# A change to a kernel

A Trainium2 kernel in raw Bass. Each change is traced through the code before it is run; then its result is given, and at the end why.

## The inputs

From the reference program:

~~~python
D_MODEL = 1024
BATCH = 1
SEQ = 512
DEPTH = 2
GRID_W = 64
CTX_LEN = 256
EPS = 1e-6
N_BRANCH = 4
BR_W = 512
CONV_K = 31
RET_HEADS = 4
RET_DIM = BR_W // RET_HEADS
MLSTM_HEADS = 4
MLSTM_DIM = BR_W // MLSTM_HEADS
MLSTM_CONV_K = 3
MLSTM_GATES = 4 * MLSTM_HEADS
ATTN_HEADS = 8
ATTN_KV_HEADS = 2
ATTN_DIM = BR_W // ATTN_HEADS
WINDOW = 128
BLOCK = 128
CHUNK = 128
ROPE_BASE = 10000.0
NEG_INIT = -1e30
PEER_HEADS = 8
PEER_KEYS = 128
PEER_EXPERTS = PEER_KEYS * PEER_KEYS
PEER_QDIM = 256
PEER_TOPK = 16
PEER_TOKENS = 128
CONV_IN = 2 * BR_W
RET_IN = 4 * BR_W
MLSTM_IN = 4 * BR_W + MLSTM_GATES
ATTN_IN = ATTN_HEADS * ATTN_DIM + 2 * ATTN_KV_HEADS * ATTN_DIM
GATE_IN = N_BRANCH * D_MODEL
IN_SPLITS = (CONV_IN, RET_IN, MLSTM_IN, ATTN_IN, GATE_IN)
P_IN = CONV_IN + RET_IN + MLSTM_IN + ATTN_IN + GATE_IN
kernel_name = "hybrid_gated_dit_peer_block"
~~~

The reference program's inputs, by name, type and shape:

~~~text
x: float32 [1, 512, 1024]
c: float32 [1, 1024]
ctx: float32 [1, 256, 1024]
c_ctx: float32 [1024]
mod_w: float32 [2, 1024, 6144]
mod_b: float32 [2, 6144]
norm1_g: float32 [2, 1024]
norm2_g: float32 [2, 1024]
w_in: float32 [2, 1024, 10000]
conv_w: float32 [2, 31, 512]
conv_b: float32 [2, 512]
conv_ln_g: float32 [2, 512]
conv_ln_b: float32 [2, 512]
ret_decay: float32 [2, 2, 4]
mlstm_conv_w: float32 [2, 3, 1024]
mlstm_conv_b: float32 [2, 1024]
mlstm_gate_b: float32 [2, 4, 4]
attn_sink: float32 [2, 8]
w_branch: float32 [2, 4, 512, 1024]
w_out: float32 [2, 1024, 1024]
peer_wq: float32 [2, 1024, 2048]
peer_keys: float32 [2, 2, 128, 128]
peer_u: float32 [2, 16384, 1024]
peer_v: float32 [2, 16384, 1024]
final_g: float32 [1024]
~~~

## The kernel

This version passes the check below. Parts that the changes do not touch are left out, as marked.

~~~python
from contextlib import ExitStack
from typing import NamedTuple
import numpy as np
import concourse.bass as bass
from concourse import mybir
P = 128
D = 1024
KD = D // P
CTX, LAT = 256, 512
TOK = CTX + LAT
NB = TOK // P
CB = CTX // P
# ... lines 13 to 19 left out
EPS = 1e-6
NEG = -1e30
HEADS, TOPK, KEYS = 8, 16, 128
EXPERTS = KEYS * KEYS
SLOTS = HEADS * TOPK
FINAL_AFTER = SLOTS + SLOTS // 4
# ... lines 26 to 44 left out
BANKS = 5
# ... lines 46 to 85 left out
PC0, PL0, PL1 = Call("peer0", 0, 0, (0, 1)), Call("peer1", 0, 2, (2, 3, 4, 5)), Call("peer2", 1, 6, (2, 3, 4, 5))
CALLS = {"c0": PC0, "l0": PL0, "l1": PL1}
def gather_tables():
# ... lines 89 to 94 stand in the diff
            elif it == last + 1:
                u_ring, v_ring = (), range(8 if call is PC0 else 14)
# ... lines 97 to 100 left out
            for n in range(SLOTS):
                for kind, ring, i, step in (("u", u_ring, it, "dot"), ("v", v_ring, it - 1, "v_summed")):
                    if call.first <= i <= last:
                        x = ring[n % len(ring)] if len(ring) in (4, 8, 14) else ring[((it - call.first - 1) * SLOTS + n) % 6]
                        buffer[kind, i, n], before[kind, i, n] = x, reader.get(x)
                        reader[x] = (step, i, n)
    return buffer, before
# ... lines 108 to 113 stand in the diff
    def put(name, a):
        nonlocal at
        a = np.broadcast_to(np.asarray(a, np.float32), (P, a.shape[-1]))
        CONST[name] = (at, a.shape[-1])
        parts.append(a)
        at += a.shape[-1]
# ... lines 120 to 125 left out
        first = (d % (2 * nf)) < nf
# ... lines 127 to 137 left out
    put("behind", np.maximum(i[:, None] - i[None], 0))
    put("maskprev", np.where(i[None] >= i[:, None], 0.0, NEG))
# ... lines 140 to 146 stand in the diff
    put("colup", (i * 1.0)[:, None])
    return np.concatenate(parts, axis=1)
# ... lines 149 to 176 left out
    def sem(self, name):
        if name not in self.sems:
            self.sems[name] = self.ctx.enter_context(self.nc.semaphore(name))
            self.count[name] = 0
        return self.sems[name]
    def done(self, ins, sem, step=None, by=1):
# ... lines 183 to 187 left out
    def at(self, *step):
        sem, value = self.known[step] if self.known else ("first_building", 1)
        return self.sem(sem), value
    def mark(self, step, sem):
        self.sem(sem)
        self.marks[step] = (sem, self.count[sem])
# ... lines 194 to 215 left out
def first(g, n):
    for _ in range(n):
        yield next(g)
def units(p):
    nb, rotated = p.n // P, 1 if p.t0 else 0
    return dict(ret=12 + nb + 4 * rotated, scan=2 * nb + 4, mls=13 + nb, rows=2 + ROWS_LATER + nb, attn_in=9 + nb + 5 * rotated,
                attn_mix=4 * nb + 2, merge=36)
def query_units(p, f):
    order = []
# ... lines 225 to 232 left out
def late_units(p):
    part, taps = iter([(x, e) for x in merge_parts(p, 0)[0] for e in range(2)]), iter([("taps", h, x) for h in range(2) for x in range(8)])
# ... lines 235 to 238 left out
    order = [("conv", "conv_g", 0), ("conv", "conv_a", 0)] + merged(1) + some(2)
    order += [("conv", "conv_g", 1)] + some(2) + [("conv", "conv_a", 1)] + some(2)
    for _ in range(5):
# ... lines 242 to 256 left out
def build(nc, ins, out, known):
    ctx = ExitStack()
# ... lines 259 to 265 stand in the diff
            a = arena[:, top[0]:top[0] + n]
# ... lines 267 to 269 left out
        banks = [ctx.enter_context(nc.psum_tensor(f"bank{i}", [P, 512], F32)) for i in range(8)]
        CT, PR, SM = take(NCONST), take(NPAR), take(640)
        WR = take(RING * KD * W)
        HT = take(KD * LAT)
        LATER = arena[:, top[0]:top[0] + LATER_RING * MOD_K * COLS * W]
        WSP = take(SLOTS * 32)
        SCO = take(NSCORE)
        GAP, YP, XS = take(W), take(D), take(D)
        RT = take(3336)
        H2R = take(2 * D)
        GR = take(8 * D)
        low0, low1 = top[0] - (SLOTS * 32 + NSCORE + W + 2 * D + 3336 + 10 * D), top[0]
        MA = take(SIZE - top[0])
        MAN = MA.shape[1]
        WRr = WR.rearrange("p (r n) -> p r n", r=RING)
        def const(name):
            at, n = CONST[name]
            return CT[:, at:at + n]
# ... lines 288 to 301 left out
        SSQ, RSQ, RSB = small(NB), small(NB), small(NB)
# ... lines 303 to 311 left out
        ident = const("ident")
        def rows4(a, b):
            return a.rearrange("p (b t) -> p b t", b=b)
        def lay(base, *sizes):
            got, x = [], base
            for n in sizes:
                got.append(MA[:, x:x + n])
                x += n
            assert x <= MAN, (x, MAN)
            return got
# ... lines 322 to 429 left out
        H2T = HT.rearrange("p (k f t) -> p k f t", k=KD, f=2)[:, :, 0, :]
# ... lines 431 to 441 left out
        def peer_work(call):
# ... lines 443 to 447 left out
            gt, dots, ac, w_, iu, it, sv, si, sif, cand, cand2, cv, ci, cf, i1, i2, ce, cs = got
            extra = MA[:, MAN - 6 * D:MAN]
            row = [GR[:, x * D:(x + 1) * D] for x in range(8)] + [extra[:, x * D:(x + 1) * D] for x in range(6)]
            return dict(dots=dots, act=ac, w=w_, ws=WSP.rearrange("p (g x) -> p g x", g=4),
                        idxu=[iu.bitcast(U32)[:, x * SLOTS:(x + 1) * SLOTS] for x in range(2)],
                        idxt=[it.bitcast(U32)[:, x * SLOTS:(x + 1) * SLOTS] for x in range(IDX_RING)],
                        gate=[gt[:, x * SLOTS:(x + 1) * SLOTS] for x in range(2)],
                        row=row, h2=[H2R[:, 0:D], H2R[:, D:]],
                        oh=rows4(SCO, SLOTS), s2=[cand2[:, 0:KEYS], cand2[:, KEYS:]],
                        sv=rows4(sv, 16), si=si.bitcast(U32), si3=rows4(si.bitcast(U32), 16), siff=sif,
# ... lines 458 to 463 stand in the diff
        def w_view(a, k):
# ... lines 465 to 483 left out
        def whole(src, k=KD):
# ... lines 485 to 491 left out
        LATER_PLAN = [("mod", l, g, half) for l, g in MOD_LATER for half in range(KD // MOD_K)]
# ... lines 493 to 560 left out
            def finish(self):
                if self.stg is not None:
                    fl.mark(("end", self.name, self.stg), self.sem)
                self.stg = None
            def stage(self, s):
                self.finish()
                self.part(s[1])
                n = STAGES.index(s)
                self.stg = s
                for other in ENG if n else ():
                    self.eng.wait_ge(*at("end", other, STAGES[n - 1]))
            def step(self, *step):
                fl.count[self.sem] += 1
                if step:
                    fl.marks[step] = (self.sem, fl.count[self.sem])
                return fl.sem(self.sem), 1
            def latest(self, but=0):
                return fl.sem(self.sem), fl.count[self.sem] - but
        def side_by_side(win, main, side, steps, share, costs=None):
# ... lines 580 to 592 left out
        last_in, taken = {}, {"next": 0, "banks": BANKS, **{r: 0 for r in BESIDE}}
# ... lines 594 to 596 left out
        def _(eng):
# ... lines 598 to 600 left out
            def turn(dst, src, eye):
                return nc.tensor.transpose(dst, src, eye)
# ... lines 603 to 679 left out
                fl.mark(("full", ("mod", l, g)), th.sem)
# ... lines 681 to 871 left out
                def turned(c):
                    b = bank(("myT", pn, h, c))
                    eng.wait_ge(*at("myn", pn, h, c))
                    for x in range(2):
                        i = turn(b[:, x * P:(x + 1) * P], M["y"][:, c, x * P:(x + 1) * P], ident)
                    i.then_inc(*mn.step("full", ("myT", pn, h, c)))
# ... lines 878 to 976 left out
                    fl.mark(("full", ("as", pn, t, f, 0)), mn.sem)
# ... lines 978 to 1005 left out
                def values(t, f):
                    kb, _ = key_blocks(t)
                    b = bank(("ay", pn, t, f), ring)
                    eng.wait_ge(*at("apt", pn, t, f))
                    for y, j in enumerate(kb):
                        for g in range(AKV):
                            i = mm(b[g * AD:(g + 1) * AD, 0:P], A["V"][:, j, g * AD:(g + 1) * AD], A["PT"][:, g, y, :],
                                   start=(y == 0), stop=(y == len(kb) - 1), tile_position=(0, g * AD))
                    i.then_inc(*mn.step("full", ("ay", pn, t, f)))
# ... lines 1015 to 1129 left out
            def turned(th, name, src, ready, at_col):
                eng.wait_ge(*at(*ready))
                it = name[1]
                if it > 0:
                    eng.wait_ge(*at("read", (name[0], it - 1)))
                nc.tensor.transpose(banks[5][:, at_col:at_col + P], src, ident).then_inc(*th.step("full", name))
            def peer(call):
                G = peer_work(call)
                def v_sum(it, n):
                    g, m = divmod(n, 32)
                    if n == 0:
                        eng.wait_ge(*at("spread", it))
# ... lines 1142 to 1147 left out
                               start=(m == 0), stop=(m == 31), tile_position=(0, 32 * j))
                    i.then_inc(*pr.step("v_summed", it, n))
# ... lines 1150 to 1156 stand in the diff
                        if n == 40 and it == call.first:
                            turned(pr, ("idxT", it), G["i2"], ("experts", it), 0)
                        if n == (HEADS - 1) * TOPK + 4 and it + 1 <= last:
                            turned(pr, ("idxT", it + 1), G["i2"], ("experts", it + 1), 0)
# ... lines 1161 to 1167 stand in the diff
            def normed(p):
# ... lines 1169 to 1242 left out
        def _(eng):
# ... lines 1244 to 1251 left out
                v.tensor_tensor(raw, b[:, 0:p.n], const(sin), ALU.mult).then_inc(*mn.step("read", (tag + "_rot", p.name, m)))
# ... lines 1253 to 1419 left out
                    v.tensor_tensor(y[:, m, :], y[:, m, :], b[:, 0:p.n], ALU.subtract).then_inc(*mn.step("read", ("conv", "mean", pn)))
# ... lines 1421 to 1531 left out
                        fl.mark(("read", ("rB", pn, h, c)), mn.sem)
# ... lines 1533 to 1562 left out
                v.tensor_scalar(F_[0:64, :], b[64:128, 0:p.n], GB[64:128, 1:2], None, ALU.add).then_inc(*mn.step("read", ("mgate", pn)))
# ... lines 1564 to 1711 left out
                            fl.mark(("read", ("mAB", pn, h, d, c, x)), mn.sem)
# ... lines 1713 to 1807 left out
                    v.tensor_reduce(MX[:, c], A["S"][:, x % 2, :, 0:n + 1], AX, ALU.max).then_inc(*mn.step())
# ... lines 1809 to 1833 left out
                            v.scalar_tensor_tensor(acc, g, 1.0, b[:, :], ALU.add, ALU.mult).then_inc(*mn.step("read", ("branch", pn, f, j, i_, q)))
                        else:
                            v.scalar_tensor_tensor(g, g, 1.0, b[:, :], ALU.add, ALU.mult).then_inc(*mn.step("read", ("branch", pn, f, j, i_, q)))
# ... lines 1837 to 1865 left out
                        v.tensor_tensor(xj, xj, tmp, ALU.add).then_inc(*mn.step("added", pn, t))
# ... lines 1867 to 1876 left out
                    v.tensor_tensor(in_pieces(H2[:, x % 2, :]), in_pieces(H2[:, x % 2, :]), SH2, ALU.add).then_inc(*mn.step("h2", pn, t))
# ... lines 1878 to 1923 left out
            def centre(r, G, it):
                v.tensor_tensor(G["ce"], G["cv"], G["cv"][:, :, 0:1].to_broadcast([P, HEADS, TOPK]), ALU.subtract)\
                    .then_inc(*r.step("centred", it))
                v.tensor_copy(G["siff"], G["si"]).then_inc(*r.step())
                eng.wait_ge(*r.latest())
            def pick_keys(r, G, x):
# ... lines 1930 to 1932 left out
                eng.wait_ge(*r.latest())
# ... lines 1934 to 1940 stand in the diff
                    o = OH[:, h * TOPK:(h + 1) * TOPK, :]
                    v.tensor_tensor(o, o, pick, ALU.mult).then_inc(*r.step())
                eng.wait_ge(*r.latest())
                v.tensor_reduce(G["i1" if x == 0 else "i2"], OH, AX, ALU.add).then_inc(*r.step())
                eng.wait_ge(*r.latest())
            def experts(r, G, l, it):
                v.scalar_tensor_tensor(G["i2"], G["i1"], float(KEYS), G["i2"], ALU.mult, ALU.add).then_inc(*r.step())
                eng.wait_ge(*r.latest())
                v.tensor_scalar(G["i2"], G["i2"], float(l * EXPERTS), None, ALU.add).then_inc(*r.step("experts", it))
                eng.wait_ge(*r.latest())
                v.tensor_copy(G["idxu"][it % 2], G["i2"]).then_inc(*r.step("idxu", it))
            def turned_indices(r, G, it):
# ... lines 1953 to 1965 stand in the diff
                mn.stage((f"query{f}", p.name))
# ... lines 1967 to 1981 left out
            def peer(call):
# ... lines 1983 to 1985 left out
                def weigh(it, h):
                    hs = slice(h * TOPK, (h + 1) * TOPK)
                    eng.wait_ge(*at("gelu", it, h))
                    if h == 0 and it > 0:
                        eng.wait_ge(*at("full", ("wT", it - 1)))
                    v.tensor_tensor(G["w"][:, hs], G["gate"][it % 2][:, hs], G["act"][:, hs], ALU.mult)\
                        .then_inc(*pr.step("weighed", it, h))
# ... lines 1993 to 2039 left out
                for s in range(ROUTE):
# ... lines 2041 to 2046 left out
                        experts(pr, G, l, first)
                    if s == ROUTE - 1:
# ... lines 2049 to 2065 stand in the diff
                                    weigh(it, h - 1)
                                if it == first:
# ... lines 2068 to 2070 left out
                                if n == SLOTS - 1:
                                    weigh(it, HEADS - 1)
# ... lines 2073 to 2079 stand in the diff
            def normed(p):
                if woven(p):
# ... lines 2082 to 2131 left out
            pr.part("peer2")
            for _ in rest(L1):
# ... lines 2134 to 2157 stand in the diff
            act = nc.scalar.activation
            def dma(dst, src, sem, step=None):
                fl.done(eng.dma_start(dst, src), sem, step, by=16)
# ... lines 2161 to 2248 left out
                                fl.mark(("read", (tag, pn, 2 * h + m, part)), mn.sem)
# ... lines 2250 to 2266 left out
                                fl.mark(("read", (tag, pn, 2 * h + m)), mn.sem)
# ... lines 2268 to 2287 left out
                fl.mark(("read", ("conv", "var", pn)), mn.sem)
# ... lines 2289 to 2317 left out
                            fl.mark(("read", (tag, pn, c)), mn.sem)
# ... lines 2319 to 2328 left out
                        fl.mark(("read", ("rg", pn, 2 * h + m)), mn.sem)
# ... lines 2330 to 2352 left out
                        fl.mark(("read", ("rS", pn, h, c)), mn.sem)
# ... lines 2354 to 2370 left out
                        fl.mark(("read", ("rA", pn, h, c)), mn.sem)
# ... lines 2372 to 2380 left out
                        fl.mark(("read", ("ryT", pn, h, c)), mn.sem)
# ... lines 2382 to 2413 left out
                    fl.mark(("read", (tag, pn, c)), mn.sem)
                def gated(tag, m):
                    dst = M["K"][:, m, :] if tag == "mk" else YS(p, 2)[:, 2 * h + m, :]
                    eng.wait_ge(*at("mconv", pn, tag, h, m))
                    act(dst, dst, ACT.Silu).then_inc(*mn.step())
# ... lines 2419 to 2438 left out
                        fl.mark(("read", ("mo", pn, 2 * h + m)), mn.sem)
# ... lines 2440 to 2510 left out
                fl.mark(("read", ("ak", pn, 0)), mn.sem)
# ... lines 2512 to 2537 left out
                        fl.mark(("read", ("aq", pn, c)), mn.sem)
# ... lines 2539 to 2615 left out
                        fl.mark(("read", ("gate", pn, f, j, i_, "pair", q)), mn.sem)
# ... lines 2617 to 2672 left out
                    fl.mark(("read", ("score", pn, t, g)), mn.sem)
# ... lines 2674 to 2678 left out
            def gate_exp(th, G, it):
                eng.wait_ge(*at("centred", it))
                act(G["ce"], G["ce"], ACT.Exp).then_inc(*th.step("gate_exp", it))
            def peer(call):
                G, l = peer_work(call), call.l
                last = call.first + len(call.blocks) - 1
                def gelu(it, h):
                    hs = slice(h * TOPK, (h + 1) * TOPK)
                    eng.wait_ge(*at("dot", it, (h + 1) * TOPK - 1))
                    act(G["act"][:, hs], G["dots"][:, hs], ACT.Gelu).then_inc(*pr.step("gelu", it, h))
                def spread(it):
                    eng.wait_ge(*at("spread_zero", call.name))
                    if it > 0:
                        eng.wait_ge(*at("v_summed", it - 1, SLOTS - 1))
                    eng.wait_ge(*at("full", ("wT", it)))
                    act(G["ws"][:, :, 0:1024:33], banks[5][:, P:2 * P].rearrange("p (g m) -> p g m", g=4), ACT.Copy)\
                        .then_inc(*pr.step("spread", it))
                    fl.mark(("read", ("wT", it)), pr.sem)
                def rows_in(it):
                    eng.wait_ge(*at("h2_stored", it))
# ... lines 2699 to 2708 stand in the diff
                    t = call.blocks[it - call.first]
                    if it > 0:
                        eng.wait_ge(*at("x_stored", it - 1))
                    for j in range(COLS):
                        dma(XS[32 * j:32 * j + 32, :].rearrange("p (g c) -> p g c", g=4), quarters(t, j), "xs_in", ("xs_in", it))
                def x_out(it):
                    t = call.blocks[it - call.first]
                    eng.wait_ge(*at("x_done", it))
                    for j in range(COLS):
                        dma(quarters(t, j), XS[32 * j:32 * j + 32, :].rearrange("p (g c) -> p g c", g=4), f"x_stored{t}", ("x_stored", it))
# ... lines 2719 to 2726 left out
                for s in range(ROUTE):
# ... lines 2728 to 2734 stand in the diff
                            if k == TOPK - 1:
# ... lines 2736 to 2744 left out
                        if it > call.first:
                            if n == 2 and it > call.first + 1:
                                x_out(it - 2)
# ... lines 2748 to 2755 stand in the diff
            def normed(p):
# ... lines 2757 to 2808 left out
            for _ in rest(L1):
# ... lines 2810 to 2830 stand in the diff
            fl.done(nc.gpsimd.memset(GB, 0.0), "gb_zero", ("gb_zero",))
            def dma(dst, src, sem, step=None):
                fl.done(eng.dma_start(dst, src), sem, step, by=16)
# ... lines 2834 to 2837 left out
            def rows_stored(l, g0, g1, part):
                eng.wait_ge(*at("mod_rows", l, part))
                rows = modr[l].rearrange("s (g j n) -> j s g n", g=MOD_GROUPS, j=COLS)
# ... lines 2841 to 2854 left out
            def gathers(call):
                G = peer_work(call)
                last = call.first + len(call.blocks) - 1
                def gather(kind, it, n):
                    step = READ_BEFORE[kind, it, n]
                    x = ROW_BUFFER[kind, it, n]
                    if step:
                        eng.wait_ge(*at(*step))
                        eng.sem_inc(fl.sem("gathers_allowed"), 1)
                    table, ids = (utab, G["idxu"][it % 2]) if kind == "u" else (vtab, G["idxt"][it % IDX_RING])
                    fl.done(eng.indirect_dma_start(G["row"][x], None, table, bass.IndirectOffsetOnAxis(ids[:, n:n + 1], 0)),
                            f"row_landed{x}", (kind + "_landed", it, n), by=16)
# ... lines 2867 to 2872 stand in the diff
                        eng.sem_inc(fl.sem("gathers_allowed"), 1)
                    for n in range(SLOTS):
                        if it == call.first + 1 and call is not PC0 and n == 4:
                            for e in ENG:
                                eng.wait_ge(*at("end", e, ("query1", "l0" if call is PL0 else "l1")))
                            eng.wait_ge(*at("score_stored", call.first + 2))
                            eng.wait_ge(*at("score_stored", call.first + 3))
                            eng.sem_inc(fl.sem("gathers_allowed"), 1)
# ... lines 2881 to 2885 left out
                                eng.sem_inc(fl.sem("gathers_allowed"), 1)
# ... lines 2887 to 2890 left out
        def _(eng):
            def dma(dst, src, sem, step=None, slow=False):
                fl.done(eng.dma_start(dst, src, allow_slow_non_contiguous=slow), sem, step, by=16)
# ... lines 2894 to 2915 left out
            def scores_left(pn, x0):
                if pn in CALLS:
                    for it in range(CALLS[pn].first + x0, CALLS[pn].first + len(CALLS[pn].blocks)):
                        eng.wait_ge(*at("score_stored", it))
# ... lines 2920 to 2950 left out
            for n, (name, parts) in enumerate(PLAN):
# ... lines 2952 to 2967 left out
                if name[0] == "out" and name[3:] == ((1, 1) if name[2] == 0 else (0, 0)):
# ... lines 2969 to 2985 stand in the diff
        fl.marks["banks"] = dict(banks_of)
        return fl.marks
def program(nc, ins, out, known):
    scratch = {"x_rows": nc.dram_tensor("x_rows", (NB, P, D), F32).ap(),
               "h2_rows": nc.dram_tensor("h2_rows", (10, P, D), F32).ap(),
               "score_rows": nc.dram_tensor("score_rows", (10, P, NSCORE), F32).ap(),
               "ret_state": nc.dram_tensor("ret_state", (DEPTH, 2, 2, P, W), F32).ap(),
               "mls_state": nc.dram_tensor("mls_state", (DEPTH, 2, 2, P, 2 * E1), F32).ap(),
               "attn_kv": nc.dram_tensor("attn_kv", (DEPTH, P, 2 * CTX), F32).ap(),
               "mod_rows": nc.dram_tensor("mod_rows", (DEPTH, 2, 6 * D), F32).ap()}
# ... lines 2996 to 3018 left out
    for _ in range(2):
        nc = bacc.Bacc("TRN2", target_bir_lowering=False, num_devices=1)
        ins = {k: nc.dram_tensor(f"in_{k}", a.shape, F32, kind="ExternalInput").ap() for k, a in arrays.items()}
# ... lines 3022 to 3025 left out
~~~

## The check

Each version is built for the chip and then run in the instruction-level simulator with its race detector on. The run must end, and the outputs must be finite and agree with the reference within bounds. A version can fail by a data race, a semaphore race, a deadlock, NaN or inf, wrong values, a read of memory that it has not written, or a refusal by the build. The simulator fills memory that was never written with NaN and refuses most reads of bytes that still belong to an earlier tile.

## Change 1, to the kernel above

~~~diff
--- before.py
+++ after.py
@@ -89,6 +89,14 @@
     buffer, before = {}, {}
     for call in (PC0, PL0, PL1):
         last, reader = call.first + len(call.blocks) - 1, {}
+        if call is PL1:
+            rows = [("u", call.first, n, n % 8, "dot") for n in range(SLOTS)]
+            order = [("v", call.first, "v_summed"), ("u", call.first + 1, "dot"), ("v", call.first + 1, "v_summed")]
+            rows += [(kind, i, n, (y * SLOTS + n) % 6, step) for y, (kind, i, step) in enumerate(order) for n in range(SLOTS)]
+            for kind, i, n, x, step in rows:
+                buffer[kind, i, n], before[kind, i, n] = x, reader.get(x)
+                reader[x] = (step, i, n)
+            continue
         for it in range(call.first, last + 2):
             if it == call.first:
                 u_ring, v_ring = range(8), ()
@@ -108,6 +116,12 @@
 ROW_BUFFER, READ_BEFORE = gather_tables()
 ROUTE = 4
 LEAD = 12
+DENSE = (PL1,)
+PART = KEYS // 2
+NT = 2 * P
+TOGETHER = 8
+GROUPS = NT // TOGETHER
+LANDING = 3
 CONST = {}
 def const_table():
     parts, at = [], 0
@@ -140,7 +154,7 @@
     put("masknext", np.where(i[None] <= i[:, None], 0.0, NEG))
     put("ones", np.ones((P, P)))
     put("mean512", np.full((P, P), 1.0 / BR))
-    put("iota16", np.arange(TOPK)[None])
+    put("iota", np.arange(P)[None])
     put("colup1", (i + 1.0)[:, None])
     put("coldown1", (float(P) - i)[:, None])
     put("coldown", (P - 1.0 - i)[:, None])
@@ -259,7 +273,7 @@
     with ctx:
         fl = Flow(nc, ctx, known)
         at = fl.at
-        SIZE = 53100
+        SIZE = 53208
         arena = ctx.enter_context(nc.sbuf_tensor("arena", [P, SIZE], F32))
         top = [0]
         def take(n):
@@ -458,6 +472,20 @@
                         sif=rows4(sif, 16), cand=cand, cand2=cand2, cv=rows4(cv, HEADS), cif=ci.bitcast(U32),
                         ci=rows4(ci.bitcast(U32), HEADS), cu=i2.bitcast(U32), cf=cf, i1=i1, i2=i2,
                         ce=rows4(ce, HEADS), csum=cs)
+        def slot_gates(G, x):
+            return G["gate"][0] if x == 0 else G["dots"]
+        def dense_work():
+            wr = lambda x: WR[:, x * D:(x + 1) * D]
+            w0 = low1 - 2 * D
+            ids = HT.rearrange("p (k f t) -> p k f t", k=KD, f=2)[:, 0:3, 1, :]
+            return dict(ut=[wr(x).rearrange("p (k i) -> p k i", k=KD) for x in range(2)], u=[wr(2 + x) for x in range(LANDING)],
+                        v=[wr(2 + LANDING + x) for x in range(LANDING)], scores=WR[:, 5 * D:7 * D],
+                        w=arena[:, w0:w0 + PART * NT].rearrange("p (i n) -> p i n", i=PART), ids=ids,
+                        b=[SCO[:, x * D:(x + 1) * D].rearrange("p (n i) -> p n i", n=TOGETHER) for x in range(2)],
+                        a=[H2R[:, x * 512:(x + 1) * 512].rearrange("p (n i) -> p n i", n=TOGETHER) for x in range(2)])
+        def final_work():
+            wr = lambda x: WR[:, x * D:(x + 1) * D]
+            return dict(sq=wr(0), tmp=wr(1), x=[wr(2), wr(3), SCO[:, 0:D], SCO[:, D:2 * D]], gain=wr(4), gate=H2R[:, 0:D])
         w_in = ins["w_in"]
         modr, xd, h2d, scd = ins["mod_rows"], ins["x_rows"], ins["h2_rows"], ins["score_rows"]
         retd, mlsd, attd, m0d = ins["ret_state"], ins["mls_state"], ins["attn_kv"], None
@@ -1150,7 +1178,7 @@
                 for s in range(ROUTE):
                     yield 0.1
                 last = call.first + len(call.blocks) - 1
-                for it in range(call.first, last + 2):
+                for it in range(call.first, call.first + 1 if call in DENSE else last + 2):
                     for n in range(SLOTS):
                         if it > call.first:
                             v_sum(it - 1, n)
@@ -1161,7 +1189,106 @@
                         if n == SLOTS - 1 and it <= last:
                             turned(pr, ("wT", it), G["w"], ("weighed", it, HEADS - 1), P)
                         yield 0.5
+                if call in DENSE:
+                    dense(call, v_sum)
                 fl.mark(("end", "tensor", call.name), pr.sem)
+            def dense(call, v_sum):
+                G, N = peer_work(call), dense_work()
+                it0, it1, d0, d1 = range(call.first, call.first + 4)
+                for x in range(BANKS):
+                    eng.wait_ge(*at("read", last_in[x]))
+                v0, v1 = iter(range(SLOTS)), iter(range(SLOTS))
+                def summed(it, rows, n):
+                    for _ in range(n):
+                        for m in rows:
+                            v_sum(it, m)
+                            break
+                def turned_slots(it):
+                    eng.wait_ge(*at("routed", it))
+                    if it == d0:
+                        eng.wait_ge(*at("read", ("wT", it0)))
+                        eng.wait_ge(*at("read", ("idxT", it1)))
+                    else:
+                        eng.wait_ge(*at("read", ("slotsT", d0)))
+                    for x, src in enumerate((G["i1"], G["i2"], slot_gates(G, it - d0))):
+                        i = turn(banks[5][:, x * P:(x + 1) * P], src, ident)
+                    i.then_inc(*pr.step("full", ("slotsT", it)))
+                def turned_u(a, e, b):
+                    if e == 0 or a == PART:
+                        eng.wait_ge(*at("u_tile", a))
+                    for k in range(4):
+                        i = turn(b[:, k * P:(k + 1) * P], N["u"][a % LANDING][:, (4 * e + k) * P:(4 * e + k + 1) * P], ident)
+                    i.then_inc(*pr.step("u_turned", a, e))
+                def products(a):
+                    for e in range(2):
+                        eng.wait_ge(*at("ut", a, e))
+                    for k in range(KD):
+                        i = mm(banks[4][:, 0:NT], N["ut"][a % 2][:, k, :], H2T[:, k, :], start=(k == 0), stop=(k == KD - 1))
+                    i.then_inc(*pr.step("product", a))
+                def values(a, half):
+                    if half == 0:
+                        eng.wait_ge(*at("v_tile", a))
+                    for x in range(2):
+                        i = mm(banks[2 * x + half][:, :], N["w"][:, a % PART, x * P:(x + 1) * P],
+                               N["v"][a % LANDING][:, half * 512:half * 512 + 512], start=(a == 0), stop=(a == KEYS - 1))
+                    i.then_inc(*pr.step("v_used", a, half))
+                def gate_group(part, g):
+                    eng.wait_ge(*at("onehot", part, g))
+                    if g >= 2:
+                        eng.wait_ge(*at("weighted", part, g - 2))
+                    elif g == 0:
+                        eng.wait_ge(*at("gelu_d", part * PART + PART - 1))
+                    else:
+                        eng.wait_ge(*at("read", ("slotsT", d1) if part == 0 else ("wT", it1)))
+                    b = banks[4 + g % 2]
+                    for n in range(TOGETHER):
+                        i = mm(b[:, n * PART:(n + 1) * PART], N["b"][g % 2][:, n, :], N["a"][g % 2][:, n, :], start=True, stop=True)
+                    i.then_inc(*pr.step("gates_full", part, g))
+                for e in range(2):
+                    turned_u(0, e, banks[e])
+                for a in range(PART):
+                    if a + 1 < PART:
+                        for e in range(2):
+                            if a >= 1:
+                                eng.wait_ge(*at("ut", a - 1, e))
+                            turned_u(a + 1, e, banks[2 * ((a + 1) % 2) + e])
+                    if a >= 1:
+                        eng.wait_ge(*at("gelu_d", a - 1))
+                    products(a)
+                    summed(it0, v0, 1)
+                    if a == 30:
+                        turned_slots(d0)
+                    if a == 58:
+                        turned_slots(d1)
+                for g in range(GROUPS):
+                    gate_group(0, g)
+                    summed(it0, v0, 2)
+                eng.wait_ge(*at("weighted", 0, GROUPS - 1))
+                for e in range(2):
+                    turned_u(PART, e, banks[4 + e])
+                for half in range(2):
+                    values(0, half)
+                for s in range(PART):
+                    a = PART + s
+                    products(a)
+                    if s + 1 < PART:
+                        eng.wait_ge(*at("ut", a, 1))
+                        turned_u(a + 1, 1, banks[5])
+                        values(s + 1, 0)
+                        eng.wait_ge(*at("gelu_d", a))
+                        turned_u(a + 1, 0, banks[4])
+                        values(s + 1, 1)
+                turned(pr, ("wT", it1), G["w"], ("weighed", it1, HEADS - 1), P)
+                for g in range(GROUPS):
+                    gate_group(1, g)
+                    if g:
+                        summed(it1, v1, 3)
+                eng.wait_ge(*at("weighted", 1, GROUPS - 1))
+                for s in range(PART):
+                    for half in range(2):
+                        values(PART + s, half)
+                    summed(it1, v1, 1 if s % 3 else 0)
+                summed(it1, v1, SLOTS)
             def mixer(p):
                 yield from norm(p)
                 yield from normed(p)
@@ -1934,7 +2061,7 @@
                 v.tensor_copy(G["cf"], G["cu"]).then_inc(*r.step())
                 eng.wait_ge(*r.latest())
                 v.tensor_tensor(OH, G["cf"].unsqueeze(2).to_broadcast([P, SLOTS, TOPK]),
-                                const("iota16").unsqueeze(1).to_broadcast([P, SLOTS, TOPK]), ALU.is_equal).then_inc(*r.step())
+                                const("iota")[:, 0:TOPK].unsqueeze(1).to_broadcast([P, SLOTS, TOPK]), ALU.is_equal).then_inc(*r.step())
                 eng.wait_ge(*r.latest())
                 for h in range(HEADS):
                     pick = G["sif"][:, 2 * h + x, :].unsqueeze(1).to_broadcast([P, TOPK, TOPK])
@@ -1953,13 +2080,14 @@
                 eng.wait_ge(*at("full", ("idxT", it)))
                 v.tensor_copy(G["idxt"][it % IDX_RING], banks[5][:, 0:P]).then_inc(*r.step("idxt", it))
                 fl.mark(("read", ("idxT", it)), r.sem)
-            def gates(r, G, it):
+            def gates(r, G, it, to=None):
+                to = G["gate"][it % 2] if to is None else to
                 eng.wait_ge(*at("gate_exp", it))
                 v.tensor_reduce(G["csum"], G["ce"], AX, ALU.add).then_inc(*r.step())
                 eng.wait_ge(*r.latest())
                 v.reciprocal(G["csum"], G["csum"]).then_inc(*r.step())
                 eng.wait_ge(*r.latest())
-                v.tensor_tensor(G["gate"][it % 2].rearrange("p (h k) -> p h k", h=HEADS), G["ce"],
+                v.tensor_tensor(to.rearrange("p (h k) -> p h k", h=HEADS), G["ce"],
                                 G["csum"].unsqueeze(2).to_broadcast([P, HEADS, TOPK]), ALU.mult).then_inc(*r.step())
                 eng.wait_ge(*r.latest())
             def query(p, f):
@@ -2049,17 +2177,19 @@
                         gates(pr, G, first)
                     yield 0
                 last = call.first + len(call.blocks) - 1
-                for it in range(call.first, last + 2):
+                def dot(it, n):
+                    if n == 0:
+                        eng.wait_ge(*at("h2_in", it))
+                    u = G["row"][ROW_BUFFER["u", it, n]]
+                    eng.wait_ge(*at("u_landed", it, n))
+                    v.tensor_tensor_reduce(u, u, G["h2"][it % 2], 1.0, 0.0, ALU.mult, ALU.add,
+                                           G["dots"][:, n:n + 1]).then_inc(*pr.step("dot", it, n))
+                for it in range(call.first, call.first + 1 if call in DENSE else last + 2):
                     for h in range(HEADS):
                         for k in range(TOPK):
                             n = h * TOPK + k
                             if it <= last:
-                                if n == 0:
-                                    eng.wait_ge(*at("h2_in", it))
-                                u = G["row"][ROW_BUFFER["u", it, n]]
-                                eng.wait_ge(*at("u_landed", it, n))
-                                v.tensor_tensor_reduce(u, u, G["h2"][it % 2], 1.0, 0.0, ALU.mult, ALU.add,
-                                                       G["dots"][:, n:n + 1]).then_inc(*pr.step("dot", it, n))
+                                dot(it, n)
                                 if n == 60 and it == first:
                                     turned_indices(pr, G, it)
                                 if h and k == 3:
@@ -2073,7 +2203,90 @@
                             if n == SLOTS - 1 and it > call.first:
                                 scaled_sum(it - 1)
                             yield 0
+                if call in DENSE:
+                    dense(call, dot, weigh, scaled_sum)
                 fl.mark(("end", "vector", call.name), pr.sem)
+            def dense(call, dot, weigh, scaled_sum):
+                G, N = peer_work(call), dense_work()
+                it0, it1, d0, d1 = range(call.first, call.first + 4)
+                def routed(it, scores):
+                    eng.wait_ge(*at("scores_in", it))
+                    for h in range(HEADS):
+                        top_keys(pr, G, scores, h)
+                        candidates(pr, G, h)
+                    fl.mark(("searched", it), pr.sem)
+                    centre(pr, G, it)
+                    if it == d1:
+                        eng.wait_ge(*at("full", ("slotsT", d0)))
+                    for x in range(2):
+                        pick_keys(pr, G, x)
+                    gates(pr, G, it, slot_gates(G, it - d0))
+                    fl.mark(("routed", it), pr.sem)
+                def onehot(part, g):
+                    n0 = g * TOGETHER
+                    ids = lambda x, n: N["ids"][:, x, n0:n0 + TOGETHER].unsqueeze(2).to_broadcast([P, TOGETHER, n])
+                    keys = lambda i, n: const("iota")[:, i:i + n].unsqueeze(1).to_broadcast([P, TOGETHER, n])
+                    A, B = N["a"][g % 2], N["b"][g % 2]
+                    if n0 in (0, P):
+                        eng.wait_ge(*at("read", ("slotsT", d0 + n0 // P)))
+                    v.tensor_tensor(A, ids(0, PART), keys(part * PART, PART), ALU.is_equal).then_inc(*pr.step())
+                    v.tensor_tensor(B, ids(1, KEYS), keys(0, KEYS), ALU.is_equal).then_inc(*pr.step())
+                    eng.wait_ge(*pr.latest(1))
+                    v.tensor_tensor(A, A, ids(2, PART), ALU.mult).then_inc(*pr.step("onehot", part, g))
+                def weighted(part, g):
+                    if g == 0:
+                        eng.wait_ge(*at("gelu_d", part * PART + PART - 1))
+                    eng.wait_ge(*at("gates_full", part, g))
+                    w = N["w"][:, :, g * TOGETHER:(g + 1) * TOGETHER]
+                    v.tensor_tensor(w, w, banks[4 + g % 2][:, :].rearrange("p (n i) -> p i n", n=TOGETHER), ALU.mult)\
+                        .then_inc(*pr.step("weighted", part, g))
+                def gated(part):
+                    onehot(part, 0)
+                    for g in range(GROUPS):
+                        if g + 1 < GROUPS:
+                            onehot(part, g + 1)
+                        weighted(part, g)
+                routed(d0, SCO)
+                routed(d1, N["scores"])
+                gated(0)
+                scaled_sum(it0)
+                for s in range(PART):
+                    h, k = divmod(2 * s, TOPK)
+                    for n in (2 * s, 2 * s + 1):
+                        dot(it1, n)
+                    if h and k == 4:
+                        weigh(it1, h - 1)
+                weigh(it1, HEADS - 1)
+                gated(1)
+                finals(call, scaled_sum)
+            def finals(call, scaled_sum):
+                F = final_work()
+                def normed(x):
+                    t, X = call.blocks[x], F["x"][x]
+                    eng.wait_ge(*at("ssq3", t))
+                    v.tensor_scalar(RSQ[:, t:t + 1], SSQ[:, t:t + 1], 1.0 / D, EPS, ALU.mult, ALU.add).then_inc(*pr.step())
+                    eng.wait_ge(*pr.latest())
+                    v.reciprocal(RSQ[:, t:t + 1], RSQ[:, t:t + 1]).then_inc(*pr.step("rsq3", t))
+                    eng.wait_ge(*at("rs3", t))
+                    v.scalar_tensor_tensor(X, X, RSB[:, t:t + 1], F["gain"], ALU.mult, ALU.mult).then_inc(*pr.step("result", t))
+                def added(x):
+                    t, X = call.blocks[x], F["x"][x]
+                    eng.wait_ge(*at("xf_in", t))
+                    for half in range(2):
+                        c = slice(half * 512, half * 512 + 512)
+                        eng.wait_ge(*at("v_used", KEYS - 1, half))
+                        v.tensor_tensor(F["tmp"][:, c], banks[2 * (x - 2) + half][:, :], F["gate"][:, c], ALU.mult).then_inc(*pr.step())
+                    for half in range(2):
+                        c = slice(half * 512, half * 512 + 512)
+                        eng.wait_ge(*pr.latest(1))
+                        v.tensor_tensor(X[:, c], X[:, c], F["tmp"][:, c], ALU.add).then_inc(*pr.step("xf_added", t))
+                eng.wait_ge(*at("final_rows"))
+                normed(0)
+                scaled_sum(call.first + 1)
+                for x in (2, 3):
+                    added(x)
+                for x in (2, 3, 1):
+                    normed(x)
             def mixer(p):
                 yield from norm(p)
                 yield from normed(p)
@@ -2134,24 +2347,10 @@
                 pass
             side = peer(PL1)
             side_by_side("t1", tail(L1, 1), side, ROUTE + SLOTS, 1.0)
-            for _ in first(side, 2 * SLOTS + FINAL_AFTER):
+            mn.stage(("final", "final"))
+            mn.finish()
+            for _ in side:
                 pass
-            mn.stage(("final", "final"))
-            FG, XF = lay(0, D, 4 * D)
-            XF = rows4(XF, 4)
-            eng.wait_ge(*at("final_g"))
-            for x in range(4):
-                if x == 3:
-                    for _ in side:
-                        pass
-                t = CB + x
-                eng.wait_ge(*at("ssq3", t))
-                v.tensor_scalar(RSQ[:, t:t + 1], SSQ[:, t:t + 1], 1.0 / D, EPS, ALU.mult, ALU.add).then_inc(*mn.step())
-                eng.wait_ge(*mn.latest())
-                v.reciprocal(RSQ[:, t:t + 1], RSQ[:, t:t + 1]).then_inc(*mn.step("rsq3", t))
-                eng.wait_ge(*at("rs3", t))
-                v.scalar_tensor_tensor(XF[:, x, :], XF[:, x, :], RSB[:, t:t + 1], FG, ALU.mult, ALU.mult).then_inc(*mn.step("result", t))
-            mn.finish()
         @block.scalar
         def _(eng):
             mn, pr = Thread(eng, "scalar"), Thread(eng, "scalar")
@@ -2699,10 +2898,11 @@
                     if it >= 2:
                         eng.wait_ge(*at("dot", it - 2, SLOTS - 1))
                     dma(G["h2"][it % 2], h2d[it], f"h2_in{it % 2}", ("h2_in", it))
-                def scores_in(it):
+                def scores_in(it, to=SCO):
                     eng.wait_ge(*at("score_stored", it))
-                    eng.wait_ge(*at("experts", it - 1))
-                    dma(SCO, scd[it], "scores_in", ("scores_in", it))
+                    if to is SCO:
+                        eng.wait_ge(*at("experts", it - 1))
+                    dma(to, scd[it], "scores_in" if to is SCO else "last_scores_in", ("scores_in", it))
                 def quarters(t, j):
                     return xd[t].rearrange("(g m) (j c) -> j m g c", g=4, j=COLS)[j]
                 def x_in(it):
@@ -2728,7 +2928,7 @@
                     if s == 2:
                         gate_exp(pr, G, call.first)
                     yield 0
-                for it in range(call.first, last + 2):
+                for it in range(call.first, call.first + 1 if call in DENSE else last + 2):
                     for n in range(SLOTS):
                         h, k = divmod(n, TOPK)
                         if it <= last:
@@ -2748,8 +2948,67 @@
                             if n == 24:
                                 x_in(it - 1)
                         yield 0
-                x_out(last)
+                if call in DENSE:
+                    dense(call, gelu, spread, scores_in, x_in, x_out)
+                else:
+                    x_out(last)
                 fl.mark(("end", "scalar", call.name), pr.sem)
+            def dense(call, gelu, spread, scores_in, x_in, x_out):
+                G, N, F = peer_work(call), dense_work(), final_work()
+                it0, it1, d0, d1 = range(call.first, call.first + 4)
+                scores_in(d0)
+                scores_in(d1, N["scores"])
+                x_in(it0)
+                def ut(a, e, b):
+                    eng.wait_ge(*at("u_turned", a, e))
+                    act(N["ut"][a % 2][:, 4 * e:4 * e + 4, :], b[:, :].rearrange("p (k i) -> p k i", k=4), ACT.Copy)\
+                        .then_inc(*pr.step("ut", a, e))
+                def gelu_d(a):
+                    eng.wait_ge(*at("product", a))
+                    act(N["w"][:, a % PART, :], banks[4][:, 0:NT], ACT.Gelu).then_inc(*pr.step("gelu_d", a))
+                def slots(it):
+                    eng.wait_ge(*at("full", ("slotsT", it)))
+                    x = it - d0
+                    act(N["ids"][:, :, x * P:(x + 1) * P], banks[5][:, 0:3 * P].rearrange("p (k n) -> p k n", k=3), ACT.Copy)\
+                        .then_inc(*pr.step("read", ("slotsT", it)))
+                for e in range(2):
+                    ut(0, e, banks[e])
+                for a in range(PART):
+                    if a + 1 < PART:
+                        for e in range(2):
+                            ut(a + 1, e, banks[2 * ((a + 1) % 2) + e])
+                    gelu_d(a)
+                    if a in (22, 50):
+                        gate_exp(pr, G, d0 if a == 22 else d1)
+                    if a in (30, 58):
+                        slots(d0 if a == 30 else d1)
+                for e in range(2):
+                    ut(PART, e, banks[4 + e])
+                for s in range(PART):
+                    a = PART + s
+                    gelu_d(a)
+                    if s + 1 < PART:
+                        for e in (1, 0):
+                            ut(a + 1, e, banks[4 + e])
+                    h, k = divmod(2 * s, TOPK)
+                    if h and k == 0:
+                        gelu(it1, h - 1)
+                    if s == 4:
+                        x_out(it0)
+                    if s == 24:
+                        x_in(it1)
+                gelu(it1, HEADS - 1)
+                spread(it1)
+                def size(x):
+                    t = call.blocks[x]
+                    eng.wait_ge(*at("xf_in" if x < 2 else "xf_added", t))
+                    act(F["sq"], F["x"][x], ACT.Square, accum_out=SSQ[:, t:t + 1]).then_inc(*pr.step("ssq3", t))
+                    eng.wait_ge(*at("rsq3", t))
+                    act(RSB[:, t:t + 1], RSQ[:, t:t + 1], ACT.Sqrt).then_inc(*pr.step("rs3", t))
+                size(0)
+                x_out(it1)
+                for x in (2, 3, 1):
+                    size(x)
             def mixer(p):
                 yield from norm(p)
                 yield from normed(p)
@@ -2810,21 +3069,10 @@
                 pass
             side = peer(PL1)
             side_by_side("t1", tail(L1, 1), side, ROUTE + SLOTS, 1.0)
-            for _ in first(side, 2 * SLOTS + FINAL_AFTER):
+            mn.stage(("final", "final"))
+            mn.finish()
+            for _ in side:
                 pass
-            mn.stage(("final", "final"))
-            FG, XF, SQX = lay(0, D, 4 * D, D)
-            XF = rows4(XF, 4)
-            for x in range(4):
-                if x == 3:
-                    for _ in side:
-                        pass
-                t = CB + x
-                eng.wait_ge(*at("xf_in", t))
-                act(SQX, XF[:, x, :], ACT.Square, accum_out=SSQ[:, t:t + 1]).then_inc(*mn.step("ssq3", t))
-                eng.wait_ge(*at("rsq3", t))
-                act(RSB[:, t:t + 1], RSQ[:, t:t + 1], ACT.Sqrt).then_inc(*mn.step("rs3", t))
-            mn.finish()
         @block.gpsimd
         def _(eng):
             fl.done(nc.gpsimd.memset(EPSC, EPS), "eps_set", ("eps",))
@@ -2867,6 +3115,13 @@
                 if call.first:
                     eng.wait_ge(*at("dot", call.first - 1, SLOTS - 1))
                     eng.wait_ge(*at("v_summed", call.first - 1, SLOTS - 1))
+                if call in DENSE:
+                    for kind, it in (("u", call.first), ("v", call.first), ("u", call.first + 1), ("v", call.first + 1)):
+                        eng.wait_ge(*at("idxu" if kind == "u" else "idxt", it))
+                        eng.sem_inc(fl.sem("gathers_allowed"), 1)
+                        for n in range(SLOTS):
+                            gather(kind, it, n)
+                    return
                 for it in range(call.first, last + 2):
                     if it <= last:
                         eng.wait_ge(*at("idxu", it))
@@ -2969,17 +3224,41 @@
                     out_rows([p for p in PASSES if p.name == name[1]][0], name[2])
             for e in ENG:
                 eng.wait_ge(*at("end", e, ("query1", "l1")))
-            scores_left("l1", 2)
-            FG, XF = lay(0, D, 4 * D)
-            dma(FG, ins["final_g"].rearrange("(o d) -> o d", o=1).to_broadcast([P, D]), "final_g_loaded", ("final_g",))
-            for x in range(4):
-                t = CB + x
-                eng.wait_ge(*at("x_stored", PL1.first + x))
-                dma(rows4(XF, 4)[:, x, :], xd[t], f"xf_in{x}", ("xf_in", t))
-            for x in range(4):
-                t = CB + x
+            N, F = dense_work(), final_work()
+            it0, it1, d0, d1 = range(PL1.first, PL1.first + 4)
+            def tile(kind, a):
+                x = a % LANDING
+                if a >= LANDING:
+                    eng.wait_ge(*(at("u_turned", a - LANDING, 1) if kind == "u" else at("v_used", a - LANDING, 1)))
+                    if kind == "u":
+                        eng.wait_ge(*at("u_turned", a - LANDING, 0))
+                elif kind == "v":
+                    eng.wait_ge(*at("searched", d1))
+                rows = PL1.l * EXPERTS + a * KEYS
+                dma(N[kind][x], ins["peer_" + kind][rows:rows + KEYS, :], f"{kind}_tile_loaded{x}", (kind + "_tile", a))
+            for a in range(PART + 1):
+                tile("u", a)
+            tile("v", 0)
+            for s in range(PART - 1):
+                tile("u", PART + 1 + s)
+                tile("v", s + 1)
+            for s in range(PART):
+                tile("v", PART + s)
+                if s == 8:
+                    eng.wait_ge(*at("u_turned", KEYS - 1, 0))
+                    dma(F["gain"], ins["final_g"].rearrange("(o d) -> o d", o=1).to_broadcast([P, D]), "final_rows_loaded")
+                    dma(F["gate"], modr[PL1.l, 0:1, 5 * D:6 * D].to_broadcast([P, D]), "final_rows_loaded", ("final_rows",))
+                    for x in (0, 2, 3):
+                        t = PL1.blocks[x]
+                        if x == 0:
+                            eng.wait_ge(*at("x_stored", it0))
+                        dma(F["x"][x], xd[t], f"xf_in{x}", ("xf_in", t))
+            eng.wait_ge(*at("x_stored", it1))
+            dma(F["x"][1], xd[PL1.blocks[1]], "xf_in1", ("xf_in", PL1.blocks[1]))
+            for x in (0, 2, 3, 1):
+                t = PL1.blocks[x]
                 eng.wait_ge(*at("result", t))
-                dma(out[0, x * P:(x + 1) * P, :], rows4(XF, 4)[:, x, :], "result_stored")
+                dma(out[0, x * P:(x + 1) * P, :], F["x"][x], "result_stored")
             fl.mark(("stored",), "result_stored")
             if known is not None:
                 eng.wait_ge(fl.sem("result_stored"), fl.count["result_stored"])
~~~

### Trace

1. The diff, in order.
   - `gather_tables`: for PL1, u of the first block uses 8 rows, then v/u/v use six rows (0 to 5).
   - Constants: `DENSE`, `PART` 64, `NT` 256, `TOGETHER` 8, `GROUPS` 32, `LANDING` 3. `iota16` becomes `iota` with 128 columns, and SIZE goes from 53100 to 53208.
   - `dense_work` and `final_work`: aliases over WR, SCO, H2R, HT and the arena from `low1 - 2 * D`.
   - Tensor: `dense` with banks 0-5, steps `u_turned`, `product`, `v_used`, `gates_full`, `slotsT`.
   - Vector: `dot` is factored out; `routed`, `onehot`, `weighted` and `finals` are new.
   - Scalar: `scores_in(to=)`, `ut`, `gelu_d`, `slots`, `size`.
   - Gpsimd: four straight gather passes.
   - Sync: `tile("u"/"v", a)` on `u_tile_loaded{x}` / `v_tile_loaded{x}`, then the final rows.
   - The old final stages are removed.

2. Space. 53208 × 4 = 212832 bytes per partition. The Trainium skill's SBUF page gives about 208 KiB usable, so hardly any room remains. The constants grow by 112 columns and SIZE by 108, so MA loses 4 columns. `lay` asserts its bound, and the other sizes are left out. No overflow is shown.

3. Gather rows. v(6) n=0 takes row 0, whose last reader is dot(6,120), and `READ_BEFORE` carries that wait. u(7) n=0 takes row 128 % 6 = 2, last read by v_sum(6,122). Tensor issues 64 sums of v(6) in the first loop and 2 × 32 in the groups, 128 in all, so these readers arrive before `dot(it1, n)` is needed.

4. `w` starts at gather rows 6 and 7. Can `gelu_d(0)` overwrite a u row still being read? It waits for `product` 0, and tensor reaches that only after `turned(... ("wT", it0) ...)`, which waits on `("weighed", it0, 7)`. Vector reaches that step after all 128 dots. Later gathers avoid rows 6 and 7. Ordered.

5. Routing. `routed(d0)` puts gates in `gate[0]`; `routed(d1)` puts them in `dots`. `i1` and `i2` are rewritten for d1 only after `at("full", ("slotsT", d0))`. `dot(it1, 0)` rewrites `dots` after `gated(0)`, whose one-hot at g=16 waits on the read of slotsT(d1). The scores of d1 lie in WR rows 5-6; v tile 0 waits on `searched` d1, so it does not land over them.

6. Part 0 tiles. u tiles land in WR rows 2, 3, 4 by `a % 3`. For a=1: `turned_u(1, 0, banks[2])` waits on `("u_tile", 1)`, then e=1 follows on the same queue. For a=63 the order is again e=0, then e=1. The guard is `if e == 0 or a == PART:`, which suits this order, because e=0 always comes first. Reuse of landing row `a % 3` waits on both `u_turned(a-3, ...)` steps in sync. Banks: a=1 uses 2 and 3, a=2 uses 0 and 1 after `ut(0, e)`.

7. One-hot groups. Each matmul has a [128,128] stationary and a [128,64] moving operand; eight outputs fill 512 columns. Each is a complete group, so repeated `start=True` in one bank clears bits but keeps data, as the Trainium skill's PSUM page states. Bank 4 waits on `gelu_d(63)` at g=0, bank 5 on the slotsT(d1) read at g=1, and g ≥ 2 on `weighted(g-2)`. The A product waits on `latest(1)`, which covers the A comparison.

8. Part 1 start. `turned_u(64, 0)` and `turned_u(64, 1)` both pass the guard, by `a == PART`. `values(0, half)` waits on v tile 0. At s=0, a=64: `products(64)`, then
   `eng.wait_ge(*at("ut", a, 1))`
   `turned_u(a + 1, 1, banks[5])`
   Here the call is `turned_u(65, 1, ...)`. The guard is false: e is 1 and 65 is not 64. So no wait on `("u_tile", 65)` precedes four transposes reading columns 512 to 1023 of landing row 65 % 3 = 2, WR row 4.

9. Can another wait order that tile's landing? Its wait comes only at `turned_u(a + 1, 0, banks[4])`, which is later. Between stands `values(s + 1, 0)`, also later, and it waits on the v semaphore. The earlier waits are:
   - `ut(64, 1)`, which depends on u tile 64;
   - `products(64)`, which needs only `ut(64, *)`;
   - v tile 0, which sync issues before u tile 65.

   Scalar and vector never wait on `u_tile`. Sync issues `tile("u", 65)` after waiting on `u_turned(62, 1)` and `u_turned(62, 0)`, but nothing relates completion of that DMA to tensor.

10. Middle and last trips. At s=30, a=94: `turned_u(95, 1)` reads row 95 % 3 = 2. Previous waits are u tile 94 and v tile 30; sync issues v 30 before u 95. At s=62, a=126: `turned_u(127, 1)` reads row 127 % 3 = 1 with waits only up to u tile 126 and v tile 62, and sync issues v 62 before u 127. The gap is on all 63 trips, on every schedule. The bytes held tile a-2 earlier, so an early read gives old finite data, not NaN.

11. Part 1 banks otherwise. `product(a)` is in bank 4; `turned_u(a+1, 0)` waits on `gelu_d(a)`, and the next product waits on both `ut`. Bank 5 waits on `ut(a, 1)`. `gelu_d(64+s)` overwrites w[s] after product(64+s), issued after `values(s, *)`; matmuls complete in order. The sums in banks 0-3 open at a=0 and close at a=127, with nothing else writing there.

12. Finals. The gain, gate and x DMAs at s=8 follow `v_used(69, 1)`, after all part 1 gate groups, so SCO, H2R and WR rows 2-4 are free. In `added`, `latest(1)` names the first product, then the second. How the tail's x rows for blocks 2 and 3 are ordered before sync reads them is in left-out lines.

13. Cycles. Vector's `routed` needs scalar's scores and `gate_exp` at a=22 and 50; scalar needs tensor products 0 to 22, which need no routing. Tensor's `turned_slots` at a=30 comes after. wT(it1) needs the dots of it1, whose gathers need v_summed(it0), finished in part 0. No cycle appears.

14. Weighing. The certain fault is the transpose of the second half of u tiles 65 to 127 with no order against their landing DMA: a write and a read of WR rows 2-4 in SBUF. The race detector would be expected to report it at tile 65, before any value comparison. The left-out lines cannot add a wait inside the printed `turned_u` or between the printed calls. Forecast: a data race.

Verdict before the run: it fails with a data race (chance of passing: 3 in 100).

### Result

The version failed with a data race.

~~~text
RaceCondition: Single-core race (core 0)
READ(arena) without proper synchronization with prior op WRITE(arena) that updates u_tile_loaded2 to 352, but this READ only waited on u_tile_loaded2 >= 336. The prior op is SDMA packets on HWDGE queue of SP (qSPDynamicHW) engines 0,1,2,3,4,5,6,7,8,9,10,11,12,13,14,15 (#406 on engine 0).
Prior Instruction I-43945 :  SP DMACopy wait:S[peer2_tensor]>=252 out=[dt.float32@arena_set+8500:[[53208, 128], [1, 1024]]] in=[dt.float32@in_peer_u_set+25296896:[[1024, 128], [1, 1024]]] queue=qSPDynamicHW mode=Copy oob_is_err=True cce_op=AluOpType.bypass single_packet=False ant_dge_precooked=True  update:S[u_tile_loaded2]+=16
Current Instruction I-15393 :  PE Matmult wait:S[peer2_scalar]>=209 out=[dt.float32@bank5_set:[[512, 128], [1, 128]]] in=[dt.float32@arena_set:[[53208, 128], [1, 128]], dt.float32@arena_set+9012:[[53208, 128], [1, 128]]] start_tensor_calc=True stop_tensor_calc=True is_transpose=True tile_size=(128, 128) tile_position=(0, 0) 
~~~

## Trying a fix

Steps 8 to 10 found this fault. The write reaching 352 on `u_tile_loaded2` is u tile 65, the row's 22nd landing; the read, at 9012 (8500 + 512), waited only for tile 62's 336. The wait must precede whichever half comes first; widening the guard keeps the bank order.

~~~diff
--- before.py
+++ after.py
@@ -1215,5 +1215,5 @@
                     i.then_inc(*pr.step("full", ("slotsT", it)))
                 def turned_u(a, e, b):
-                    if e == 0 or a == PART:
+                    if e == 0 or a >= PART:
                         eng.wait_ge(*at("u_tile", a))
                     for k in range(4):
~~~

From tile 64 on, each half now waits for its tile's full count before its transposes. The second wait is harmless: tile a + 3 is issued only after both `u_turned` steps of tile a. Sync issues u tile 65 + s before v tile s + 1, so no cycle appears. No space or count of steps changes. Waits on `v_tile` already precede half 0, the first in order. The remaining risk is a later fault in the second gates or `finals`, which the race hid. Chance of passing: 80 in 100.

The patched version failed with a data race.

~~~text
RaceCondition: Single-core race (core 0)
WRITE(arena) without proper synchronization with prior op READ(arena) which is DVE instruction #6517, but this WRITE is only synchronized with DVE instructions through #6516.
Prior Instruction I-29152 : DVE TensorTensor wait:S[peer2_vector]>=1047 out=[dt.float32@arena_set+20788:[[53208, 128], [1, 512]]] in=[dt.float32@arena_set+20788:[[53208, 128], [1, 512]], dt.float32@arena_set+5428:[[53208, 128], [1, 512]]] op=AluOpType.add  update:S[peer2_vector]++1
Current Instruction I-29157 : DVE TensorTensor wait:S[peer2_tensor]>=965 out=[dt.float32@arena_set+5428:[[53208, 128], [1, 512]]] in=[dt.float32@bank2_set:[[512, 128], [1, 512]], dt.float32@arena_set+28476:[[53208, 128], [1, 512]]] op=AluOpType.mult  update:S[peer2_vector]++1
~~~

### A second try, on top of the first

The first fault is gone; another that it hid now shows, in `finals`. The write goes to `F["tmp"]`, first half (5428), from `banks[2]`: `added(3)`. The prior read, #6517, is `added(2)`'s first add, into SCO (20788). It waits for 1047, the first product; the products count 1047 and 1048, the adds 1049 and 1050. The second add waits for 1048, #6516, so nothing orders `added(3)`'s product, which waits only on `xf_in` and `v_used`, after #6517. The change's single `tmp`, reused by `for x in (2, 3)`, causes this; its second half has the same gap. Needed are waits for 1049, then 1050. `latest(1)` before each product gives exactly these. In `size`, `F["sq"]` is also reused, but the wait on `rsq3` orders it.

~~~diff
--- before.py
+++ after.py
@@ -2276,4 +2276,5 @@
                         c = slice(half * 512, half * 512 + 512)
                         eng.wait_ge(*at("v_used", KEYS - 1, half))
+                        eng.wait_ge(*pr.latest(1))
                         v.tensor_tensor(F["tmp"][:, c], banks[2 * (x - 2) + half][:, :], F["gate"][:, c], ALU.mult).then_inc(*pr.step())
                     for half in range(2):
~~~

Before the first product of `added(3)` the count is 1050, so `latest(1)` names 1049; before the second it is 1051 and names 1050. For x = 2 the waits name vector steps already issued, so no deadlock can follow. No step or space is added. In `normed`, X is scaled only after `ssq3`, which follows both adds. What remains unseen is short: the last three blocks and their stores, and the value comparison, which has not run yet. Chance of passing: 83 in 100.

The patched version passed the check.

The pass confirms that no reported race remained behind the two mended places, and that the outputs agree with the reference within bounds; the patched version was not run on a chip. The patch cures both faults and keeps the change whole. For tiles 65 to 127 the wait that the first patch adds is the one before half 1, which is turned first; the wait before half 0 stood there already and now repeats it. For x = 2 the new waits in `added` are not needed for either fault, since `added(2)` is the first to use `tmp`.

## Why change 1 failed

The first rule is the first message's: a read of a DMA's data needs a wait that shows that DMA complete, here one for its full completion count, so that wait must stand before whichever half is read first. A chip has no such order here either, and could transpose tile 62's bytes or a mix, giving wrong numbers.

The second rule is the second message's: a vector instruction that overwrites a scratch row needs a wait or an explicit drain covering the earlier vector instruction that read it; the check does not take queue order for that. The run shows this as a rule of the check; it does not show that a chip would give wrong numbers at this second place.

Before the change each u row had its own `u_landed` wait in front of its dot product, and the final stage had no product row to reuse.

The trace in hindsight. The forecast of a data race was right. Steps 8 and 9 decided it, by running the guard for a=65, e=1 and by excluding other waits. Step 12 holds in what it says of `latest(1)`, but it followed only the reads of fresh products and not the reuse of `F["tmp"]` by the next block, so it missed the second race, which the first run stopped short of. Step 2 rested partly on left-out sizes; the version was built and reached the simulator with rows of 53208, so the arena fits and the bound in `lay` held. Step 12 also left the order of the tail's x rows to left-out lines; the patched version's pass shows no fault there under the check. Step 13's finding of no cycle is borne out, since that run ended.

To carry over. When one completion wait guards several parts of a loaded tile and a later phase takes the parts in another order, check for each call order that the wait stands before the first part actually read. For a scratch row reused by the next block, check also that its next write waits for its last read, on the same engine too.
